# Rescheduling the second gate's modulation product and the expert-row fetches inside the value-GEMM loop

A Trainium2 kernel in Tile, reviewed for correctness before it was run.

## The reference

~~~python
import math
import jax
import jax.numpy as jnp
from jax import lax
import numpy as np
D_MODEL = 2048
BATCH = 1
SEQ = 512
DEPTH = 1
D_SSM = D_MODEL // 2
D_ATT = D_MODEL - D_SSM
SSM_HEADDIM = 64
SSM_HEADS = D_SSM // SSM_HEADDIM
SSM_GROUPS = 2
SSM_HPG = SSM_HEADS // SSM_GROUPS
SSM_STATE = 128
CONV_WIDTH = 4
CHUNK = 128
D_CONV = D_SSM + 2 * SSM_GROUPS * SSM_STATE
ATT_HEADDIM = 64
ATT_HEADS = D_ATT // ATT_HEADDIM
ATT_KV_HEADS = 2
ATT_QPK = ATT_HEADS // ATT_KV_HEADS
WINDOW = 128
D_KV = ATT_KV_HEADS * ATT_HEADDIM
PEER_HEADS = 8
PEER_KEYS = 128
PEER_EXPERTS = PEER_KEYS * PEER_KEYS
PEER_TOPK = 16
PEER_QDIM = 256
PEER_HALF = PEER_QDIM // 2
PEER_TOKEN_BLOCK = 128
N_MOD = 6
ALPHA = (2.0 * DEPTH) ** 0.25
BETA = (8.0 * DEPTH) ** -0.25
EPS = 1e-5
SPLIT_IDX = (D_SSM,
             D_SSM + D_CONV,
             D_SSM + D_CONV + SSM_HEADS,
             D_SSM + D_CONV + SSM_HEADS + D_ATT,
             D_SSM + D_CONV + SSM_HEADS + D_ATT + D_KV)
D_IN = SPLIT_IDX[-1] + D_KV
kernel_name = "hybrid_ssd_swa_peer_deepnorm_adaln"
def layer_norm(x, g, b):
    xf = x.astype(jnp.float32)
    mu = jnp.mean(xf, axis=-1, keepdims=True)
    var = jnp.mean(jnp.square(xf - mu), axis=-1, keepdims=True)
    return ((xf - mu) * lax.rsqrt(var + EPS) * g.astype(jnp.float32) + b.astype(jnp.float32)).astype(x.dtype)
def rms_norm(x, g):
    xf = x.astype(jnp.float32)
    return xf * lax.rsqrt(jnp.mean(jnp.square(xf), axis=-1, keepdims=True) + EPS) * g.astype(jnp.float32)
def causal_dwconv(x, w, b):
    out = lax.conv_general_dilated(
        x, w[:, None, :].astype(x.dtype), window_strides=(1,), padding=[(CONV_WIDTH - 1, 0)],
        dimension_numbers=('NWC', 'WIO', 'NWC'), feature_group_count=x.shape[-1])
    return out + b.astype(x.dtype)
def ssd_chunked(xh, dt, A, Bm, Cm):
    b, s = xh.shape[:2]
    nc = s // CHUNK
    xh = xh.reshape(b, nc, CHUNK, SSM_GROUPS, SSM_HPG, SSM_HEADDIM)
    dt = dt.reshape(b, nc, CHUNK, SSM_GROUPS, SSM_HPG)
    Bm = Bm.reshape(b, nc, CHUNK, SSM_GROUPS, SSM_STATE)
    Cm = Cm.reshape(b, nc, CHUNK, SSM_GROUPS, SSM_STATE)
    a_cum = jnp.cumsum(dt * A, axis=2)
    a_t = jnp.moveaxis(a_cum, 2, -1)
    seg = a_t[..., :, None] - a_t[..., None, :]
    causal = jnp.tril(jnp.ones((CHUNK, CHUNK), dtype=bool))
    decay = jnp.exp(jnp.where(causal, seg, -jnp.inf))
    cb = jnp.einsum('bclgn,bcsgn->bcgls', Cm, Bm)
    w = cb[:, :, :, None] * decay * jnp.moveaxis(dt, 2, -1)[..., None, :]
    y_diag = jnp.einsum('bcgrls,bcsgrp->bclgrp', w, xh)
    decay_to_end = jnp.exp(a_cum[:, :, -1:] - a_cum)
    states = jnp.einsum('bclgn,bclgr,bclgrp->bcgrpn', Bm, decay_to_end * dt, xh)
    chunk_decay = jnp.exp(a_cum[:, :, -1])
    def step(h, inp):
        st, dec = inp
        return dec[..., None, None] * h + st, h
    h0 = jnp.zeros((b, SSM_GROUPS, SSM_HPG, SSM_HEADDIM, SSM_STATE), jnp.float32)
    _, prev = lax.scan(step, h0, (jnp.moveaxis(states, 1, 0), jnp.moveaxis(chunk_decay, 1, 0)))
    prev = jnp.moveaxis(prev, 0, 1)
    y_off = jnp.einsum('bclgn,bcgrpn,bclgr->bclgrp', Cm, prev, jnp.exp(a_cum))
    return (y_diag + y_off).reshape(b, s, SSM_GROUPS, SSM_HPG, SSM_HEADDIM)
def sliding_window_sink_attention(q, k, v, sinks):
    f32 = jnp.float32
    b, s, _ = q.shape
    nb = s // WINDOW
    qh = q.astype(f32).reshape(b, nb, WINDOW, ATT_KV_HEADS, ATT_QPK, ATT_HEADDIM) * (ATT_HEADDIM ** -0.5)
    kh = k.astype(f32).reshape(b, nb, WINDOW, ATT_KV_HEADS, ATT_HEADDIM)
    vh = v.astype(f32).reshape(b, nb, WINDOW, ATT_KV_HEADS, ATT_HEADDIM)
    def with_prev(t):
        prev = jnp.concatenate([jnp.zeros_like(t[:, :1]), t[:, :-1]], axis=1)
        return jnp.concatenate([prev, t], axis=2)
    kb, vb = with_prev(kh), with_prev(vh)
    scores = jnp.einsum('bnqhrd,bnshd->bnhrqs', qh, kb)
    qi = jnp.arange(WINDOW)[:, None]
    kj = jnp.arange(2 * WINDOW)[None, :]
    dist = qi + WINDOW - kj
    band = (dist >= 0) & (dist < WINDOW)
    block_ids = jnp.arange(nb)[:, None, None]
    mask = band[None] & ((block_ids > 0) | (kj >= WINDOW)[None])
    scores = jnp.where(mask[None, :, None, None], scores, -jnp.inf)
    sink = sinks.astype(f32).reshape(ATT_KV_HEADS, ATT_QPK)[None, None, :, :, None, None]
    m = jnp.maximum(jnp.max(scores, axis=-1, keepdims=True), sink)
    p = jnp.exp(scores - m)
    denom = jnp.sum(p, axis=-1, keepdims=True) + jnp.exp(sink - m)
    o = jnp.einsum('bnhrqs,bnshd->bnqhrd', p / denom, vb)
    return o.reshape(b, s, D_ATT)
def hybrid_mixer(h, w_in, conv_w, conv_b, dt_bias, a_log, d_skip, ssm_norm_g, sinks, att_norm_g, w_out):
    f32 = jnp.float32
    b, s, _ = h.shape
    proj = h @ w_in
    z, xbc, dt_raw, q, k, v = jnp.split(proj, list(SPLIT_IDX), axis=-1)
    xbc = jax.nn.silu(causal_dwconv(xbc, conv_w, conv_b))
    xs, Bm, Cm = jnp.split(xbc, [D_SSM, D_SSM + SSM_GROUPS * SSM_STATE], axis=-1)
    dt = jax.nn.softplus(dt_raw.astype(f32) + dt_bias.astype(f32))
    A = -jnp.exp(a_log.astype(f32))
    xh = xs.astype(f32).reshape(b, s, SSM_GROUPS, SSM_HPG, SSM_HEADDIM)
    y = ssd_chunked(xh, dt.reshape(b, s, SSM_GROUPS, SSM_HPG), A.reshape(SSM_GROUPS, SSM_HPG),
                    Bm.astype(f32).reshape(b, s, SSM_GROUPS, SSM_STATE),
                    Cm.astype(f32).reshape(b, s, SSM_GROUPS, SSM_STATE))
    y = y + d_skip.astype(f32).reshape(SSM_GROUPS, SSM_HPG)[..., None] * xh
    y_ssd = rms_norm(y.reshape(b, s, D_SSM) * jax.nn.silu(z.astype(f32)), ssm_norm_g)
    y_att = rms_norm(sliding_window_sink_attention(q, k, v, sinks), att_norm_g)
    return jnp.concatenate([y_ssd, y_att], axis=-1).astype(h.dtype) @ w_out
def peer(h, w_q, sub_keys, u_tab, v_tab):
    f32 = jnp.float32
    b, s, d = h.shape
    blocks = h.reshape(-1, PEER_TOKEN_BLOCK, d)
    keys = sub_keys.astype(f32)
    def block(hb):
        t = hb.shape[0]
        q = (hb @ w_q).astype(f32).reshape(t, PEER_HEADS, 2, PEER_HALF)
        sc = jnp.einsum('thcd,hcnd->thcn', q, keys)
        val, idx = lax.top_k(sc, PEER_TOPK)
        cand = val[..., 0, :, None] + val[..., 1, None, :]
        cand_idx = idx[..., 0, :, None] * PEER_KEYS + idx[..., 1, None, :]
        best, pos = lax.top_k(cand.reshape(t, PEER_HEADS, PEER_TOPK * PEER_TOPK), PEER_TOPK)
        expert = jnp.take_along_axis(cand_idx.reshape(t, PEER_HEADS, PEER_TOPK * PEER_TOPK), pos, axis=-1)
        g = jax.nn.softmax(best, axis=-1)
        u = u_tab[expert]
        a = jnp.einsum('td,thkd->thk', hb, u)
        wgt = (g * jax.nn.gelu(a.astype(f32), approximate=False)).astype(hb.dtype)
        return jnp.einsum('thk,thkd->td', wgt, v_tab[expert])
    return lax.map(block, blocks).reshape(b, s, d)
def setup_inputs(seed: int = 0) -> dict:
    key = jax.random.key(seed)
    ks = jax.random.split(key, 24)
    f32 = jnp.float32
    L = DEPTH
    def nrm(k, shape, scale):
        return jax.random.normal(k, shape, f32) * scale
    x = nrm(ks[0], (BATCH, SEQ, D_MODEL), 1.0)
    c = nrm(ks[1], (BATCH, D_MODEL), 1.0)
    w_ada = nrm(ks[2], (L, D_MODEL, N_MOD * D_MODEL), 0.5 * D_MODEL ** -0.5)
    b_ada = nrm(ks[3], (L, N_MOD * D_MODEL), 0.01)
    w_in = nrm(ks[4], (L, D_MODEL, D_IN), D_MODEL ** -0.5)
    w_in = w_in.at[:, :, SPLIT_IDX[-1]:].multiply(BETA)
    conv_w = nrm(ks[5], (L, CONV_WIDTH, D_CONV), CONV_WIDTH ** -0.5)
    conv_b = nrm(ks[6], (L, D_CONV), 0.02)
    dt0 = jnp.exp(jax.random.uniform(ks[7], (L, SSM_HEADS), f32, math.log(1e-3), math.log(1e-1)))
    dt_bias = dt0 + jnp.log(-jnp.expm1(-dt0))
    a_log = jnp.log(jax.random.uniform(ks[8], (L, SSM_HEADS), f32, 1.0, 16.0))
    d_skip = 1.0 + nrm(ks[9], (L, SSM_HEADS), 0.02)
    ssm_norm_g = 1.0 + nrm(ks[10], (L, D_SSM), 0.02)
    attn_sinks = nrm(ks[11], (L, ATT_HEADS), 0.5)
    attn_norm_g = 1.0 + nrm(ks[12], (L, D_ATT), 0.02)
    w_out = nrm(ks[13], (L, D_SSM + D_ATT, D_MODEL), BETA * (D_SSM + D_ATT) ** -0.5)
    ln1_g = 1.0 + nrm(ks[14], (L, D_MODEL), 0.02)
    ln1_b = nrm(ks[15], (L, D_MODEL), 0.02)
    peer_w_q = nrm(ks[16], (L, D_MODEL, PEER_HEADS * PEER_QDIM), D_MODEL ** -0.5)
    peer_sub_keys = nrm(ks[17], (L, PEER_HEADS, 2, PEER_KEYS, PEER_HALF), PEER_HALF ** -0.5)
    peer_u = nrm(ks[18], (L, PEER_EXPERTS, D_MODEL), D_MODEL ** -0.5)
    peer_v = nrm(ks[19], (L, PEER_EXPERTS, D_MODEL), BETA)
    ln2_g = 1.0 + nrm(ks[20], (L, D_MODEL), 0.02)
    ln2_b = nrm(ks[21], (L, D_MODEL), 0.02)
    return {'x': x, 'c': c, 'w_ada': w_ada, 'b_ada': b_ada, 'w_in': w_in, 'conv_w': conv_w,
            'conv_b': conv_b, 'dt_bias': dt_bias, 'a_log': a_log, 'd_skip': d_skip,
            'ssm_norm_g': ssm_norm_g, 'attn_sinks': attn_sinks, 'attn_norm_g': attn_norm_g,
            'w_out': w_out, 'ln1_g': ln1_g, 'ln1_b': ln1_b, 'peer_w_q': peer_w_q,
            'peer_sub_keys': peer_sub_keys, 'peer_u': peer_u, 'peer_v': peer_v,
            'ln2_g': ln2_g, 'ln2_b': ln2_b}
def reference(x, c, w_ada, b_ada, w_in, conv_w, conv_b, dt_bias, a_log, d_skip, ssm_norm_g,
              attn_sinks, attn_norm_g, w_out, ln1_g, ln1_b, peer_w_q, peer_sub_keys, peer_u,
              peer_v, ln2_g, ln2_b):
    for l in range(DEPTH):
        mod = jax.nn.silu(c) @ w_ada[l] + b_ada[l]
        shift1, scale1, gate1, shift2, scale2, gate2 = [m[:, None, :] for m in jnp.split(mod, N_MOD, axis=-1)]
        h = x * (1.0 + scale1) + shift1
        y = hybrid_mixer(h, w_in[l], conv_w[l], conv_b[l], dt_bias[l], a_log[l], d_skip[l],
                         ssm_norm_g[l], attn_sinks[l], attn_norm_g[l], w_out[l])
        x = layer_norm(ALPHA * x + gate1 * y, ln1_g[l], ln1_b[l])
        h = x * (1.0 + scale2) + shift2
        y = peer(h, peer_w_q[l], peer_sub_keys[l], peer_u[l], peer_v[l])
        x = layer_norm(ALPHA * x + gate2 * y, ln2_g[l], ln2_b[l])
    return x
_first_inputs = setup_inputs
def setup_inputs(seed=0):
    import zlib
    import numpy as np
    out = dict(_first_inputs(seed))
    spreads = {}
    factors = {'b_ada': 4.423,
     'conv_b': 8.0,
     'd_skip': 8.0,
     'ssm_norm_g': 8.0,
     'attn_sinks': 8.0,
     'attn_norm_g': 8.0,
     'ln2_g': 2.875,
     'ln2_b': 2.765}
    for name, (base, spread) in spreads.items():
        noise = np.random.default_rng([zlib.crc32(name.encode()), seed]).standard_normal(out[name].shape)
        drawn = base * np.exp(spread * noise) if base else spread * noise
        out[name] = jnp.asarray(drawn.astype(out[name].dtype))
    for name, factor in factors.items():
        out[name] = (out[name] * factor).astype(out[name].dtype)
    return out
_narrow_inputs = setup_inputs
def setup_inputs(seed=0):
    out = dict(_narrow_inputs(seed))
    wider = {'d_skip': 4.18, 'ssm_norm_g': 4.71, 'attn_norm_g': 4.5, 'ln2_g': 3.23, 'ln2_b': 3.24}
    for name, times in wider.items():
        mean = out[name].mean()
        out[name] = (mean + times * (out[name] - mean)).astype(out[name].dtype)
    return out
_drawn_inputs = setup_inputs
def setup_inputs(seed=0):
    import zlib
    import numpy as np
    out = dict(_drawn_inputs(seed))
    spreads = {}
    factors = {}
    for name, (base, spread) in spreads.items():
        noise = np.random.default_rng([zlib.crc32(name.encode()), seed]).standard_normal(out[name].shape)
        drawn = base * np.exp(spread * noise) if base else spread * noise
        out[name] = jnp.asarray(drawn.astype(out[name].dtype))
    for name, factor in factors.items():
        out[name] = (out[name] * factor).astype(out[name].dtype)
    return out
~~~

## The kernel before

This version passed the check below.

Parts that the change does not touch are left out, as marked.

~~~python
import math
from contextlib import ExitStack, nullcontext
import numpy as np
import concourse.bass as bass
import concourse.tile as tile
from concourse import mybir
from concourse.masks import make_identity
F32 = mybir.dt.float32
F32R = mybir.dt.float32r
F16 = mybir.dt.float16
I32 = mybir.dt.int32
U32 = mybir.dt.uint32
AF = mybir.ActivationFunctionType
ALU = mybir.AluOpType
AX = mybir.AxisListType
PSUM = bass.MemoryType.PSUM
P = 128
S = 512
D = 2048
NK = D // P
NB = S // P
H = 16
ALPHA = 2.0 ** 0.25
EPS = 1e-5
NEG = -1.0e30
LOW = -3.0e38
WAVE = ((0, 4), (4, 4), (8, 4), (12, 2), (14, 2))
SHARE = (4, 4, 8, 8)
RATE_X = 2
RATE_Z = 2.5
RATE_S = 0.6
EARLY_Q = 6
TAIL = ((0, 1, 2), (0, 1), ())
G_SCALE = 32768.0
REST = 6
GB = 1
T0 = GB * P
ND = NB - GB
NT = S - T0
X = 32
XG = P // X
NU = NT - X
LENS = [16 // (r + 1) for r in range(8)]
NC = sum(LENS) + 8
U0 = 9
U1 = 112
C_C = 0
C_BADA = 16
C_CW = C_BADA + 64
C_CB = C_CW + 48
C_D = C_CB + 12
C_GS = C_D + 8
C_GA = C_GS + 8
C_L1G = C_GA + 8
C_L1B = C_L1G + 16
NCOL = C_L1B + 16
# ... lines 57 to 75 left out
class Tags:
    def __init__(self, pool, default=2, **bufs):
        self.pool, self.default, self.bufs, self.alias = pool, default, bufs, {}
    def tile(self, shape, dt, name, tag):
        tag = self.alias.get(tag, tag)
        return self.pool.tile(shape, dt, name=name, tag=tag, bufs=self.bufs.get(tag, self.default))
class Ring:
# ... lines 83 to 86 left out
    def tile(self, shape, dt, name, tag):
# ... lines 88 to 90 left out
        return pool.tile(shape, dt, name=name, tag=slot, bufs=1)
def body(ctx, tc, I, out, dbg=None):
    nc = tc.nc
    V, A, G, T = nc.vector, nc.scalar, nc.gpsimd, nc.tensor
    def dump(name, ap):
        if dbg is not None and name in dbg:
            nc.sync.dma_start(dbg[name], ap)
    ps = Ring()
    psp = ctx.enter_context(tc.tile_pool(name="psp", bufs=1, space=PSUM))
# ... lines 100 to 104 left out
    const = ctx.enter_context(tc.tile_pool(name="const", bufs=1))
    hp = ctx.enter_context(tc.tile_pool(name="hp", bufs=1))
    stp = ctx.enter_context(tc.tile_pool(name="stp", bufs=1))
    st = Ring()
    front = ExitStack()
    rawp = front.enter_context(tc.tile_pool(name="rawp", bufs=1))
# ... lines 111 to 114 left out
    cols = const.tile([P, NCOL], F32, name="cols")
    nc.sync.dma_start(cols, I["cols"])
    smallr = const.tile([P, 48], F32, name="smallr")
    nc.scalar.dma_start(smallr, I["small"].to_broadcast([P, 48]))
    ident = const.tile([P, P], F32, name="ident")
    make_identity(nc, ident)
    ones = const.tile([P, P], F32, name="ones")
    G.memset(ones, 1.0)
    triu = const.tile([P, P], F32, name="triu")
    G.affine_select(triu, ones, pattern=[[1, P]], compare_op=ALU.is_ge, fill=0.0, base=0, channel_multiplier=-1)
    iota = const.tile([P, P], F32, name="iota")
    G.iota(iota, pattern=[[1, P]], base=0, channel_multiplier=0, allow_small_or_imprecise_dtypes=True)
    iota16 = const.tile([P, P], F16, name="iota16")
    V.tensor_copy(iota16, iota)
    shift1 = const.tile([P, 16], F32, name="shift1")
    scale1 = const.tile([P, 16], F32, name="scale1")
    shift2 = const.tile([P, 16], F32, name="shift2")
    scale2 = const.tile([P, 16], F32, name="scale2")
    cs = const.tile([P, 16], F32, name="cs")
# ... lines 134 to 145 left out
    ct_ = const.tile([P, 16], F32, name="ct_")
    ch = const.tile([P, 16], F32, name="ch")
# ... lines 148 to 150 left out
    def split(st, raw, shape, tag, gain=None):
        hi = st.tile(shape, F32R, name="hi", tag=tag + "hi")
        lo = st.tile(shape, F32R, name="lo", tag=tag + "lo")
# ... lines 154 to 165 left out
    def rsq(pool, v, n, scale, tag):
        b = pool.tile([P, n], F32, name="rb", tag=tag + "b")
        t = pool.tile([P, n], F32, name="rt", tag=tag + "t")
        w = pool.tile([P, n], F32, name="rw", tag=tag + "w")
# ... lines 170 to 177 left out
    def ada(st, ps, ac, m, slot, dst, plus=None, pieces=((0, 1024), (1024, 1024)), n=1, tag="rawa"):
        for c0, w in pieces:
            acc = ac.tile([P, w], F32, name="acc", tag="ada")
            for k0 in range(0, 16, n):
                raw = st.tile([P, n, w], F32, name="wa", tag=tag)
                nc.sync.dma_start(raw, I["w_ada"][k0 * P:(k0 + n) * P, m * D + c0:m * D + c0 + w].rearrange(
                    "(k p) c -> p k c", p=P))
                for kt in range(k0, k0 + n):
                    with tc.issue_after(pace[0]):
                        if kt == 0:
                            V.tensor_scalar(acc, raw[:, 0, :], cs[:, 0:1], None, ALU.mult)
                        else:
                            V.scalar_tensor_tensor(acc, raw[:, kt - k0, :], cs[:, kt:kt + 1], acc, ALU.mult, ALU.add)
                    if n == 1 or kt % 2:
                        yield
            if plus is not None:
                pc = ps.tile([P, 512], F32, name="pc", tag="pc")
# ... lines 195 to 200 left out
            for j in range(w // 512):
                osl = slice(c0 + j * 512, c0 + (j + 1) * 512)
                row = ac.tile([1, 512], F32, name="grow", tag="pre")
                with tc.issue_after(pace[0]):
                    nc.scalar.dma_start(row, I["bg"][slot:slot + 1, osl])
                pc = ps.tile([P, 512], F32, name="pc", tag="pc")
# ... lines 207 to 212 left out
    pace = [None]
    def pump(gen, n):
        for _ in range(n):
            if next(gen, gen) is gen:
                return
    with ExitStack() as sa:
        mx = sa.enter_context(tc.tile_pool(name="mx", bufs=1))
        rt = Tags(sa.enter_context(tc.tile_pool(name="rt", bufs=2)), bT=1, cT=1, xdt=1, btok=1, cbm=1, hst=1, sc=1, sq=2, ada=1)
        win = I["w_in"]
        hhi = hp.tile([P, NK, S], F32R, name="hhi", tag="ahi")
        hlo = hp.tile([P, NK, S], F32R, name="hlo", tag="alo")
        turn = [0]
        def early(m, slot, dst, plus, d0, n):
            w, c0, step = n * P, d0 * P, 16 // n
            mv = SHARE[d0 // 4]
            acc = rt.tile([P, w], F32, name="acc", tag="ada")
            pc = ps.tile([P, 512], F32, name="pc", tag="pc")
            for k0 in range(0, NK, step):
                pool, tag = ((rt, "xdt"), (rt, "sc"), (mx, "ya0"), (mx, "ya1"))[turn[0] % 4]
                turn[0] += 1
                raw = pool.tile([P, step, w], F32, name="wa", tag=tag)
# ... lines 234 to 244 left out
            row = rt.tile([1, w], F32, name="erow", tag="pre")
# ... lines 246 to 254 left out
        def modulate(d0, n):
            for k in range(d0, d0 + n):
                xr = rt.tile([P, S], F32, name="xr", tag="t0")
# ... lines 258 to 260 left out
        def partgemm(src, ps_tile, k0, n, tag="raw"):
            raw = st.tile([P, n, P], F32, name="wi", tag=tag)
# ... lines 263 to 268 left out
        def colgemm(src, ps_tile, rate):
            for half in range(2):
                partgemm(src, ps_tile, half * 8, 8)
                due[0] += rate
                pump(rest, int(due[0]))
                due[0] -= int(due[0])
        def modrest():
# ... lines 276 to 280 left out
        yssd = mx.tile([P, 8, S], F32, name="yssd")
        hcw = mx.tile([P, 60], F32, name="hcw")
        V.tensor_scalar(hcw, cols[:, C_CW:C_CW + 60], 0.5, None, ALU.mult)
        def conv_silu(ci, pst, dst):
            pre = rt.tile([P, S + 3], F32, name="pre", tag="pre")
            G.memset(pre[:, 0:3], 0.0)
            A.copy(pre[:, 3:], pst)
            u = rt.tile([P, S], F32, name="cu", tag="t0")
# ... lines 289 to 291 left out
            th = rt.tile([P, S], F32, name="th", tag="t1")
# ... lines 293 to 295 left out
        def group_tiles(g):
            gt_["bT"] = rt.tile([P, S], F32, name="bT", tag="bT")
            gt_["cT"] = rt.tile([P, S], F32, name="cT", tag="cT")
            return [gt_["bT"], gt_["cT"]] + [yssd[:, g * 4 + j, :] for j in range(4)]
        dsts = group_tiles(0)
        kT = mx.tile([P, P + S], F32, name="kT")
# ... lines 302 to 305 left out
        wave = [ps.tile([P, 512], F32, name=f"pw{i}", tag=("acc", "acc", "s", "s", "po", "m", "m")[i]) for i in range(7)]
        for q, (d0, n) in enumerate(pieces):
            end = q + 1 == len(pieces)
            ahead = iter(()) if end else ada1(*pieces[q + 1])
            for i in range(7):
                partgemm(win[i if i < 6 else 12], wave[i], d0, n, ("raw", "rawa")[i % 2])
                pump(ahead, 1)
                if end and i < 6:
                    conv_silu(i, wave[i], dsts[i])
                elif end:
# ... lines 316 to 319 left out
        vtok = mx.tile([P, NB, P], F32, name="vtok")
        dt = mx.tile([P, NB, H], F32, name="dt")
        pv = [ps.tile([P, 512], F32, name=f"pv{b}", tag="ssmm"[b]) for b in range(NB)]
        for qd in range(4):
            raw = st.tile([P, 4, 256], F32, name="wv", tag="raw")
# ... lines 325 to 334 left out
        sp = [mx.tile([P, NB, H], F32, name=f"sp{i}") for i in range(4)]
# ... lines 336 to 349 left out
        an = mx.tile([P, H], F32, name="an")
        A.activation(an, smallr[:, H:2 * H], AF.Exp)
        da = mx.tile([P, NB, H], F32, name="da")
        V.scalar_tensor_tensor(da, dt, -1.0, an[:, None, :].to_broadcast([P, NB, H]), ALU.mult, ALU.mult)
        acol = mx.tile([P, NB, H], F32, name="acol")
        dte = mx.tile([P, NB, H], F32, name="dte")
        cd = mx.tile([P, NB, H], F32, name="cd")
        daf = da.rearrange("p c h -> p (c h)")
        pc = ps.tile([P, 512], F32, name="pc", tag="m")
# ... lines 359 to 365 left out
        pr = ps.tile([P, 512], F32, name="pr", tag="m")
        for b in range(NB):
            T.matmul(pr[:H, b * P:(b + 1) * P], da[:, b, :], triu, start=True, stop=True)
        asplit = mx.tile([P, S], F32R, name="asplit")
        pick = mx.tile([P, H], F32R, name="pick")
# ... lines 371 to 375 left out
        def ssd_tokens(i):
            g = ssd["g"]
            src = ssd["bT"] if i == 0 else yssd[:, g * 4 + i - 2, :]
            pt = ps.tile([P, 512], F32, name="pt", tag="m")
            for b in range(NB):
                T.transpose(pt[:, b * P:(b + 1) * P], src[:, b * P:(b + 1) * P], ident)
            if i == 0:
                btok, cbm = ssd["btok"], ssd["cbm"]
                V.tensor_copy(btok.rearrange("p c n -> p (c n)"), pt)
                pcb = ps.tile([P, 512], F32, name="pcb", tag="m")
# ... lines 386 to 396 left out
        def ssd_begin(g, bT, cT):
            ssd.update(g=g, bT=bT, cT=cT)
            ssd["xdt"] = rt.tile([P, NB, S], F32, name="xdt", tag="xdt")
            ssd["btok"] = rt.tile([P, NB, P], F32, name="btok", tag="btok")
            ssd["cbm"] = rt.tile([P, NB, P], F32, name="cbm", tag="cbm")
            ssd["hst"] = rt.tile([P, 3, S], F32, name="hst", tag="hst")
        def ssd_states():
            g, xdt, hst = ssd["g"], ssd["xdt"], ssd["hst"]
            for b in range(NB - 1):
                xd = rt.tile([P, S], F32, name="xd", tag="t0")
                V.tensor_tensor(xd.rearrange("p (r q) -> p r q", q=64), xdt[:, b, :].rearrange("p (r q) -> p r q", q=64),
                                dte[:, b, g * 8:g * 8 + 8].unsqueeze(2).to_broadcast([P, 8, 64]), ALU.mult)
                pst = ps.tile([P, 512], F32, name="pst", tag="m")
# ... lines 410 to 412 left out
                else:
                    hm = rt.tile([P, S], F32, name="hm", tag="t1")
# ... lines 415 to 418 left out
        def ssd_heads(j):
            g, xdt, hst, cbm, cT = ssd["g"], ssd["xdt"], ssd["hst"], ssd["cbm"], ssd["cT"]
            py = ps.tile([P, 512], F32, name="py", tag="po")
            for r in range(2):
                h = g * 8 + j * 2 + r
                pa = ps.tile([P, 512], F32, name="par", tag="s")
                T.matmul(pa, pick[:48, h:h + 1].to_broadcast([48, P]), asplit[:48, :], start=True, stop=True)
                e = rt.tile([P, S], F32, name="e", tag="e")
# ... lines 427 to 430 left out
                ct = rt.tile([P, 3 * P], F32, name="ct", tag="ct")
# ... lines 432 to 446 left out
        for n, i in enumerate((2, 3, 4, 5, 0, 1)):
            if n == 4:
                dsts = group_tiles(1)
            pa = ps.tile([P, 512], F32, name="pa", tag="acc")
# ... lines 451 to 454 left out
        ya = [mx.tile([P, 4, S], F32, name=f"ya{i}", tag=f"ya{i}") for i in range(2)]
        yatt = [ya[i // 4][:, i % 4, :] for i in range(8)]
        mask = mx.tile([P, 2, 256], F32, name="mask")
# ... lines 458 to 462 left out
        rsum = mx.tile([P, 8], F32, name="rsum")
        sums = {0: [], 4: []}
        def square_sum(c, y):
            n = len(sums[c])
            sq = mx.tile([P, S], F32, name="sqa", tag=f"sqa{c}") if n == 0 else rt.tile([P, S], F32, name="sq", tag="sq")
# ... lines 468 to 471 left out
            if n == 7:
                pc = ps.tile([P, 512], F32, name="pq", tag="m")
# ... lines 474 to 479 left out
        def scores(i):
            pa = ps.tile([P, 512], F32, name="pa", tag="acc")
            colgemm(win[13 + i], pa, RATE_Z)
            q = rt.tile([P, S], F32, name="q", tag="t1")
            A.copy(q, pa)
            sc = rt.tile([P, NB, 2, 256], F32, name="sc", tag="xdt" if i % 2 else "sc")
            for b0 in (0, 2):
                pS = [ps.tile([P, 512], F32, name=f"pS{r}", tag="s") for r in range(2)]
# ... lines 488 to 496 left out
            mm = rt.tile([P, NB, 2], F32, name="mm", tag="mm")
# ... lines 498 to 500 left out
            es = rt.tile([P, NB, 2], F32, name="es", tag="es")
# ... lines 502 to 504 left out
            sm = rt.tile([P, NB, 2], F32, name="sm", tag="sm")
# ... lines 506 to 512 left out
        def values(i):
            sc, sm = probs.pop(i)
            po = ps.tile([P, 512], F32, name="po", tag="po")
            for b in range(NB):
                pp = ps.tile([P, 512], F32, name="pp", tag="m")
                for r in range(2):
                    V.tensor_scalar(sc[:, b, r, :], sc[:, b, r, :], sm[:, b, r:r + 1], None, ALU.mult)
                    for kb in range(2):
                        if b == 0 and kb == 0:
                            continue
                        T.transpose(pp[:, (r * 2 + kb) * P:(r * 2 + kb + 1) * P], sc[:, b, r, kb * P:(kb + 1) * P], ident)
                pT = rt.tile([P, 4, P], F32, name="pT", tag="e")
# ... lines 525 to 537 left out
        def gate(i):
            pa = ps.tile([P, 512], F32, name="pa", tag="acc")
            colgemm(win[21 + i], pa, RATE_Z)
            zh = rt.tile([P, S], F32, name="zh", tag="t0")
            th = rt.tile([P, S], F32, name="zt", tag="t1")
# ... lines 543 to 565 left out
        rms = const.tile([P, 8], F32, name="rms")
# ... lines 567 to 575 left out
    def colgemm2(src, ps_tile, c0, c1=S, whole=True):
        if whole:
            both = st.tile([P, NK, P], F32, name="wu", tag="raw8")
            nc.sync.dma_start(both, src)
        for half in range(2):
            if whole:
                raw = both[:, half * 8:half * 8 + 8, :]
            else:
                raw = st.tile([P, 8, P], F32, name="wu", tag="raw")
# ... lines 585 to 592 left out
    with ExitStack() as sb:
        xb = sb.enter_context(tc.tile_pool(name="xb", bufs=1))
        rt = Tags(sb.enter_context(tc.tile_pool(name="rtB", bufs=2)), t1=5, ada=1)
        g1 = xb.tile([P, D], F32, name="g1")
        xres = xb.tile([P, NB, D], F32, name="xres")
        stats = xb.tile([P, NB, 4, 6], F32, name="stats")
        mv = xb.tile([P, NB, 2], F32, name="mv")
        st.slots["rawa"] = [(xb, "ra0"), (xb, "ra1")]
        gc = xb.tile([P, 16], F32, name="gc")
        bc = xb.tile([P, 16], F32, name="bc")
        hx = xb.tile([X, D], F32, name="hx")
        hf = xb.tile([P, D], F32, name="hf")
        shifting = ada(st, ps, rt, 3, 2, shift2, 0.0, ((1024, 1024),))
        def queries(hc):
            if hc % 2 == 0:
                early_q.append(ps.tile([P, 512], F32, name="pq", tag="acc"))
            at = hc % 2 * 2 * P
            colgemm2(I["w_q"][hc], early_q[-1][:, at:at + 2 * P], 0, 2 * P, False)
        def norm1(b):
# ... lines 612 to 614 left out
            for q in range(4):
                xq = xres[:, b, q * 512:(q + 1) * 512]
                V.tensor_scalar(xq, xq, mv[:, b, 0:1], rs[:, 0:1], ALU.subtract, ALU.mult)
                pt = ps.tile([P, 512], F32, name="pt", tag="m")
                for k in range(4):
                    T.transpose(pt[:, k * P:(k + 1) * P], xres[:, b, (q * 4 + k) * P:(q * 4 + k + 1) * P], ident)
                hT = rt.tile([P, 4, P], F32, name="hT", tag="hT")
# ... lines 622 to 632 left out
                if b < GB:
                    pb = ps.tile([P, 512], F32, name="pb", tag="m")
# ... lines 635 to 637 left out
                if b == NB - 1:
                    pb = ps.tile([P, 512], F32, name="pb", tag="m")
# ... lines 640 to 647 left out
        for tbs, dc in [(t, d) for t in ((0, 1), (2, 3)) for d in range(4)]:
            dsl = slice(dc * 512, (dc + 1) * 512)
            t1 = {}
            for half in (1, 0):
                pa = {b: ps.tile([P, 512], F32, name=f"po{b}", tag="acc") for b in tbs}
                for q in range(4):
                    raw = st.tile([P, 2, 512], F32, name="wo", tag="raw")
                    nc.sync.dma_start(raw, I["w_out"][dc, half * 2 + q // 2][:, q % 2 * 2:q % 2 * 2 + 2, :])
                    hi, lo, ins = split(st, raw, [P, 2, 512], "w")
                    pace[0] = ins.ins
                    for b in tbs:
                        sl = slice(b * P, (b + 1) * P)
                        for k in range(2):
                            kk = (1 - half) * 8 + q * 2 + k
                            mm3(pa[b], hhi[:, kk, sl], hlo[:, kk, sl], hi[:, k, :], lo[:, k, :],
                                q == 0 and k == 0, q == 3 and k == 1)
                    if dc or tbs[0]:
                        due[0] += RATE_S
                        pump(shifting, int(due[0]))
                        due[0] -= int(due[0])
                if tbs[0] and dc == 3 and half == 0:
                    for hc in range(EARLY_Q):
                        queries(hc)
# ... lines 671 to 675 left out
                for b in tbs:
                    if half == 1:
                        t1[b] = rt.tile([P, 512], F32, name="t1", tag="t1")
# ... lines 679 to 682 left out
                    V.scalar_tensor_tensor(xres[:, b, dsl], xres[:, b, dsl], ALPHA, t1[b], ALU.mult, ALU.add)
                    V.bn_stats(stats[:, b, dc, :], xres[:, b, dsl])
                    if dc == 3 and b >= 2:
                        norm1(b)
            if tbs[0] and dc == 0:
                run(shifting)
                V.tensor_tensor(gc, cols[:, C_L1G:C_L1G + 16], scale2, ALU.mult)
                V.tensor_tensor(bc, cols[:, C_L1B:C_L1B + 16], scale2, ALU.mult)
                V.tensor_tensor(bc, bc, shift2, ALU.add)
                norm1(0)
            if tbs[0] and dc == 1:
                norm1(1)
    front.close()
    stq = ctx.enter_context(tc.tile_pool(name="stq", bufs=1))
# ... lines 697 to 699 left out
    keep = ctx.enter_context(tc.tile_pool(name="keep", bufs=1))
    h2t = keep.tile([P, D], F32, name="h2t")
    exi = keep.tile([P, P], I32, name="exi")
    adot = keep.tile([P, P], F32, name="adot")
    gw0 = keep.tile([P, P], F32, name="gw0")
    exx = keep.tile([P, X], I32, name="exx")
    gwx = keep.tile([P, X], F32, name="gwx")
    adx = keep.tile([P, X], F32, name="adx")
    yg = Tags(ctx.enter_context(tc.tile_pool(name="yg", bufs=1)), row=3, gl=2)
    pending, count, gacc = [], [0], h2t
    ROWS = X + 2 * P
# ... lines 711 to 732 left out
    def spread_x():
        wx = rt.tile([X, P], F32, name="wx", tag="gf0")
        nc.gpsimd.dma_start(wx.rearrange("t (q r) -> t q r", q=XG), wxs.rearrange("q t r -> t q r"))
        m = rt.tile([X, 4], F32, name="mx", tag="gsm")
# ... lines 737 to 744 left out
    def fetch(pace, after, lag):
# ... lines 746 to 753 left out
        row = yg.tile([P, D], F32, name="row", tag="row")
# ... lines 755 to 760 left out
    with ExitStack() as sc_:
        sel = sc_.enter_context(tc.tile_pool(name="sel", bufs=1))
        rt = Tags(sc_.enter_context(tc.tile_pool(name="rtC", bufs=2)), best=1, pos=1, gsm=1, pf=1, eq=1, cand=1, s2=1, gq=1, oj=4,
                  qT=3, gb=1, tr0=1, tr1=1, tr2=1, gf0=1, gf1=1, gf2=1)
        rt.alias = {"ada": "gq", "pre": "qT", "oi": "qT", "keyT": "oj", "o1": "oj", "pu": "oj"}
        vals = sel.tile([P, NB, 16, 16], F32, name="vals")
        idx = sel.tile([P, NB, 16, 16], F32, name="idx")
        def top16(dv, di, src, n):
            s2 = rt.tile([P, P], F32, name="s2", tag="s2")
# ... lines 770 to 777 left out
        for n in range(2):
            r = yg.tile([P, D], F32, name="lrow", tag="row")
            nc.gpsimd.dma_start(r, I["rows"][n:n + 1, :].to_broadcast([P, D]))
            lrow.append(r)
        for b in range(NB):
            xr = yg.tile([P, D], F32, name="xr", tag="row")
# ... lines 784 to 787 left out
        for hc in range(16):
            pa = ps.tile([P, 512], F32, name="pa", tag="acc")
            c0 = 2 * P if hc < EARLY_Q else 0
            colgemm2(I["w_q"][hc], pa[:, c0:], c0)
            keyT = rt.tile([P, P], F32, name="keyT", tag="keyT")
            nc.scalar.dma_start(keyT, I["keysT"][:, hc, :])
            qT = rt.tile([P, S], F32, name="qT", tag="qT")
# ... lines 795 to 797 left out
            pS = ps.tile([P, 512], F32, name="pS", tag="m")
            iu = rt.tile([P, NB, 16], U32, name="iu", tag="iu")
# ... lines 800 to 806 left out
        gw = sel.tile([P, NB, P], F32, name="gw")
        isel = sel.tile([P, NB, P], F32, name="isel")
        jsel = sel.tile([P, NB, P], F32, name="jsel")
# ... lines 810 to 821 left out
        def second_topk(b):
            vv = vals[:, b, :, :].rearrange("p (h c) k -> p h c k", c=2)
            ii = idx[:, b, :, :].rearrange("p (h c) k -> p h c k", c=2)
            best = rt.tile([P, 8, 16], F32, name="best", tag="best")
            pos = rt.tile([P, 8, 16], U32, name="pos", tag="pos")
            cand = rt.tile([P, 8, NC], F32, name="cand", tag="cand")
# ... lines 828 to 831 left out
            code = rt.tile([P, 8, NC], F32, name="code", tag="cand")
            pairs(code, ii, float(P))
            pf = rt.tile([P, 8, 16], F32, name="pf", tag="pf")
            V.tensor_copy(pf, pos)
            yield
            for h in range(8):
                eq = rt.tile([P, 16, NC], F32, name="eq", tag="eq")
# ... lines 839 to 843 left out
            ex = exi if b < GB else rt.tile([P, P], I32, name="ex", tag="pu")
            V.tensor_copy(ex, jsel[:, b, :])
            if b >= GB:
                pu = rt.tile([P, P], I32, name="pu", tag="pu")
                V.tensor_scalar(pu, ex, 7, None, ALU.logical_shift_right)
                V.tensor_copy(isel[:, b, :], pu)
                pu = rt.tile([P, P], I32, name="pu", tag="pu")
# ... lines 851 to 855 left out
            sm = rt.tile([P, 8], F32, name="gsm", tag="gsm")
# ... lines 857 to 864 left out
        def build_g(b):
            tr = []
            for n, src in enumerate((isel, jsel, gw)):
                pt = ps.tile([P, 512], F32, name="ptg", tag="m")
                T.transpose(pt[:, :P], src[:, b, :], ident)
                t = rt.tile([P, P], F32, name=f"tr{n}", tag=f"tr{n}")
# ... lines 871 to 875 left out
            g16 = rt.tile([P, P], F16, name="g16", tag="gb")
            ghi = rt.tile([P, P], F32, name="ghi", tag="gf0")
# ... lines 878 to 882 left out
            def onehots(k):
                oj = rt.tile([P, 2, P], F16, name="oj", tag="oj")
                oi = rt.tile([P, 2, 2, P], F16, name="oi", tag="oi")
# ... lines 886 to 891 left out
                return oj, oi
            def gather(k, oj, oi, pg):
                for tt in range(2):
                    for n in range(2):
                        T.matmul(pg[:, (k % 2 * 2 + tt) * P:(k % 2 * 2 + tt + 1) * P], oj[:, tt, :], oi[:, tt, n, :],
                                 start=n == 0, stop=n == 1)
            def keep_g(k, pg):
                t4 = k // 2
                if t4 % 8 == 0:
                    gq[0] = rt.tile([P, P, 32], F32, name="gq", tag="gq")
                A.activation(gq[0][:, :, t4 % 8 * 4:t4 % 8 * 4 + 4], pg.rearrange("p (t i) -> p i t", t=4), AF.Copy,
                             scale=1.0 / G_SCALE)
                if t4 % 8 == 7:
                    nc.scalar.dma_start(gds[(b - GB) * 4 + t4 // 8].rearrange("j g x -> j (g x)"),
                                        gq[0].rearrange("p i t -> p (i t)"))
            hot, pgs = {}, {}
            for k in range(64 + 2):
                if k < 64:
                    hot[k] = onehots(k)
                if 0 <= k - 1 < 64:
                    if (k - 1) % 2 == 0:
                        pg = ps.tile([P, 512], F32, name="pg", tag="m")
                    gather(k - 1, *hot.pop(k - 1), pg)
                    pgs[k - 1] = pg
                if k >= 2 and (k - 2) % 2 == 1:
                    keep_g(k - 2, pgs.pop(k - 2))
                yield
                if k % 16 == 1 and 16 < k < 64:
                    for _ in range(REST):
                        yield
        def dense_u(i):
            pa = ps.tile([P, 512], F32, name="pa", tag="acc")
            hl = colgemm2(I["uT"][i], pa[:, :NU], T0, T0 + NU)
            gl = yg.tile([P, NU], F32, name="gl", tag="gl")
            A.activation(gl, pa[:, :NU], AF.Gelu)
            nc.scalar.dma_start(gas[i], gl)
            return hl
        choose = [second_topk(b) for b in range(NB)]
        build = [build_g(b) for b in range(GB, NB)]
        plan = make_plan()
        for i in range(U1):
            hl = dense_u(i)
            for kind, b, n in plan[i]:
                pump(choose[b] if kind == "c" else build[b - GB], n)
            if i >= U0:
                for _ in range(1 + (i % 3 == 2)):
                    fetch(hl[1].bitcast(F32)[:, 0, 0:1], hl[2].ins, 1)
        for gen in choose + build:
            run(gen)
    with ExitStack() as sv:
        rt = Tags(sv.enter_context(tc.tile_pool(name="rtD", bufs=2)), ada=1, pre=1)
        wv = sv.enter_context(tc.tile_pool(name="wv", bufs=1))
        wp3 = wv.tile([P, 2, 4, NT], F32R, name="wp3")
        fst = wv.tile([P, NB, 4, 6], F32, name="fst")
        fmv = wv.tile([P, NB, 2], F32, name="fmv")
        slots = [wp3]
        top = wv.tile([P, X], F32, name="top")
        nc.gpsimd.dma_start(top, mxs.to_broadcast([P, X]))
        held = {}
        def bring(gi, after):
            with tc.issue_after(after):
                bring_(gi)
        def bring_(gi):
            w = rt.tile([P, 4, NT], F32, name="w", tag="w")
            A.copy(w[:, :, NU:], top[:, None, :].to_broadcast([P, 4, X]))
            nc.scalar.dma_start(w[:, :, :NU], gas[gi * 4:gi * 4 + 4].rearrange("i j t -> j i t"))
            gt = rt.tile([P, NT // 32, 4, 32], F32, name="gt", tag="gt")
            nc.scalar.dma_start(gt.rearrange("p q i t -> p q (i t)"), gds[:, :, gi, :].rearrange("q j x -> j q x"))
            held[gi] = w, gt
        def weights(gi):
            w, gt = held.pop(gi)
            wr = w.rearrange("p i (q t) -> p q i t", t=32)
            V.tensor_tensor(wr, wr, gt, ALU.mult)
            wp = slots[gi % 3]
            split_into(wp[:, 0], wp[:, 1], w)
            return wp
        def finish(b, y, spread):
            V.bn_aggr(fmv[:, b, :], fst[:, b, :, :])
            q = rsq(rt, fmv[:, b, 1:2], 1, 1.0, "f")
            if spread:
                nm = rt.tile([P, 1], F32, name="nm", tag="nm")
                V.scalar_tensor_tensor(nm, fmv[:, b, 0:1], -1.0, q[:, 0:1], ALU.mult, ALU.mult)
            for hf in range(4):
                sl = slice(hf * 512, (hf + 1) * 512)
                if hf in spread:
                    A.activation(y[:, sl], y[:, sl], AF.Identity, scale=q[:, 0:1], bias=nm[:, 0:1])
                    G.tensor_tensor(y[:, sl], y[:, sl], l2g[:, sl], ALU.mult)
                    G.tensor_tensor(y[:, sl], y[:, sl], l2b[:, sl], ALU.add)
                else:
                    V.scalar_tensor_tensor(y[:, sl], y[:, sl], fmv[:, b, 0:1], l2g[:, sl], ALU.subtract, ALU.mult)
                    V.scalar_tensor_tensor(y[:, sl], y[:, sl], q[:, 0:1], l2b[:, sl], ALU.mult, ALU.add)
                eng = nc.sync if hf % 2 else nc.scalar
                eng.dma_start(out[b * P:(b + 1) * P, sl], y[:, sl])
        def big(src):
            r = yg.tile([P, D], F32, name="big", tag="row")
            nc.scalar.dma_start(r, src)
            return r
        ws = {}
        for i in range(U1, P):
            hl = dense_u(i)
            for _ in range(1 + (i % 3 == 2)):
                fetch(hl[1].bitcast(F32)[:, 0, 0:1], hl[2].ins, 1)
            if i == P - 8:
                bring(0, hl[2].ins)
            if i == P - 6:
                bring(1, hl[2].ins)
            if i == P - 4:
                ws[0] = weights(0)
            if i == P - 2:
                bring(2, hl[2].ins)
        yacc = hp.tile([P, NB, D], F32, name="yacc", tag="ahi")
        l2g = yacc[:, ND, :]
        wpr = hp.tile([P, 2, 2, 4, NT], F32R, name="wpr", tag="alo")
        slots += [wpr[:, 0], wpr[:, 1]]
        nc.scalar.dma_start(l2g, I["rows"][2:3, :].to_broadcast([P, D]))
        ws[1] = weights(1)
        bring(3, hl[2].ins)
        g2 = None
        gate2 = ada(st, ps, rt, 5, 1, g2s, pieces=tuple((c0, 512) for c0 in range(0, D, 512)), n=4, tag="raw8")
        for sg in range(16):
            last = sg == 15
            for dc in range(4):
                dsl = slice(dc * 512, (dc + 1) * 512)
                pa = [ps.tile([P, 512], F32, name=f"pv{b}", tag="acc") for b in range(ND)]
                final = last and dc == 3
                hls = []
                for part in range(2):
                    gi = sg * 2 + part
                    hl = []
                    both = st.tile([P, 4, 512], F32, name="wvv", tag="raw8")
                    nc.sync.dma_start(both, I["vT"][gi, dc])
                    for n in range(2):
                        raw = both[:, 2 * n:2 * n + 2, :]
                        if final and part + n == 2:
                            hi = rt.tile([P, 2, 512], F32R, name="hi", tag="w")
                            lo = rt.tile([P, 2, 512], F32R, name="lo", tag="gt")
                            hl.append((hi, lo, split_into(hi, lo, raw)))
                        else:
                            hl.append(split(st, raw, [P, 2, 512], "w"))
                    hls += hl
                    if final:
                        continue
                    for b in range(ND):
                        sl = slice(b * P, (b + 1) * P)
                        for i in range(4):
                            hi, lo = hl[i // 2][:2]
                            mm3(pa[b], ws[gi][:, 0, i, sl], ws[gi][:, 1, i, sl], hi[:, i % 2, :], lo[:, i % 2, :],
                                part == 0 and i == 0, part == 1 and i == 3)
                    if sg < 15 and (dc, part) in ((1, 1), (3, 1)) and sg * 2 + 4 + dc // 2 < 32:
                        bring(sg * 2 + 4 + dc // 2, hl[1][2].ins)
                    if not last and (dc, part) in ((1, 0), (3, 0)):
                        nx = sg * 2 + 2 + dc // 2
                        ws[nx] = weights(nx)
                    if sg > 1 and part == 0:
                        pace[0] = hl[1][2].ins
                        pump(gate2, 1)
                    if sg < 14:
                        for n in range(1 + (part + dc == 4 or (sg % 4, dc, part) == (0, 1, 0))):
                            fetch(hl[n][1].bitcast(F32)[:, 0, 0:1], hl[1][2].ins, 1)
                done = [None]
                for b in range(ND):
                    if final:
                        sl = slice(b * P, (b + 1) * P)
                        for i in range(8):
                            w, (hi, lo) = ws[sg * 2 + i // 4], hls[i // 2][:2]
                            with tc.issue_after(done[0]) if done[0] else nullcontext():
                                ins = mm3(pa[b], w[:, 0, i % 4, sl], w[:, 1, i % 4, sl], hi[:, i % 2, :], lo[:, i % 2, :],
                                          i == 0, i == 7)
                        done[0] = ins.ins
                    ya = yacc[:, b, dsl]
                    if sg == 0:
                        A.copy(ya, pa[b])
                        continue
                    if last:
                        t = rt.tile([P, 512], F32, name="tl", tag="lrow")
                        V.tensor_tensor(t, pa[b], g2[:, dsl], ALU.mult)
                        V.tensor_tensor(ya, ya, t, ALU.add)
                        V.bn_stats(fst[:, GB + b, dc, :], ya)
                        if dc == 3:
                            finish(GB + b, yacc[:, b, :], TAIL[b])
                        continue
                    V.tensor_tensor(ya, ya, pa[b], ALU.add)
                    if sg == 14:
                        r = rt.tile([P, 512], F32, name="rs", tag="lrow")
                        with tc.issue_after(hls[0][2].ins):
                            nc.scalar.dma_start(r, resid[GB + b, :, dsl])
                        V.tensor_tensor(ya, ya, g2[:, dsl], ALU.mult)
                        V.scalar_tensor_tensor(ya, r, ALPHA, ya, ALU.mult, ALU.add)
            if sg == 13:
                while pending or count[0] < ROWS:
                    fetch(hl[1][1].bitcast(F32)[:, 0, 0:1], hl[1][2].ins, 1)
                g2 = big(g2s[0:1, :].to_broadcast([P, D]))
                l2b = big(I["rows"][3:4, :].to_broadcast([P, D]))
                r = big(resid[0])
                for dc in range(4):
                    dsl = slice(dc * 512, (dc + 1) * 512)
                    V.tensor_tensor(gacc[:, dsl], gacc[:, dsl], g2[:, dsl], ALU.mult)
                    V.scalar_tensor_tensor(gacc[:, dsl], r[:, dsl], ALPHA, gacc[:, dsl], ALU.mult, ALU.add)
                    V.bn_stats(fst[:, 0, dc, :], gacc[:, dsl])
                finish(0, gacc, ())
def host(inputs):
    f = lambda n: np.asarray(inputs[n])
    x = f("x")[0]
    cs = np.ascontiguousarray
    colv = lambda v: v.reshape(-1, P).T
    w = f("w_in")[0]
    z, xbc, dtw, q, k, v = np.split(w, [1024, 2560, 2576, 3600, 3728], axis=1)
    perm = np.concatenate([np.r_[i * 64:(i + 1) * 64, (8 + i) * 64:(9 + i) * 64] for i in range(8)])
    order = []
    for g in range(2):
        order += [np.arange(1024 + g * 128, 1152 + g * 128), np.arange(1280 + g * 128, 1408 + g * 128)]
        order += [np.arange((g * 4 + j) * 128, (g * 4 + j + 1) * 128) for j in range(4)]
    xo = np.concatenate(order)
    wi = np.concatenate([xbc[:, xo], k, q[:, perm], z], axis=1)
    wi = wi.reshape(NK, P, 29, P).transpose(2, 1, 0, 3)
    wvdt = np.concatenate([v, dtw, np.zeros((D, 112), w.dtype)], axis=1).reshape(NK, P, 256).transpose(1, 0, 2)
    ba = f("b_ada")[0].reshape(6, D)
    cw = f("conv_w")[0][:, xo].reshape(4, 12, P).transpose(2, 1, 0).reshape(P, 48)
    cols = np.concatenate([
        colv(f("c")[0]), colv(ba[0]), colv(ba[1]), colv(ba[3]), colv(ba[4]), cw, colv(f("conv_b")[0][xo]),
        colv(np.repeat(f("d_skip")[0], 64)), colv(f("ssm_norm_g")[0]), colv(f("attn_norm_g")[0][perm]),
        colv(f("ln1_g")[0]), colv(f("ln1_b")[0])], axis=1)
    sinks = f("attn_sinks")[0].reshape(2, 8).T.reshape(-1)
    wo = f("w_out")[0]
    wo = np.concatenate([wo[:1024], wo[1024:][perm]], axis=0)
    wo = wo.reshape(4, 4, P, 4, 512).transpose(3, 0, 2, 1, 4)
    u, vt = f("peer_u")[0], f("peer_v")[0]
    a = {
        "x": x,
        "xT": x.T.reshape(NK, P, S).transpose(1, 0, 2),
        "cols": cols,
        "small": np.concatenate([f("dt_bias")[0], f("a_log")[0], sinks])[None, :],
        "w_ada": f("w_ada")[0],
        "bg": np.stack([ba[2], ba[5]]),
        "w_in": wi,
        "w_vdt": wvdt,
        "w_out": wo,
        "rows": np.stack([f("ln1_g")[0], f("ln1_b")[0], f("ln2_g")[0], f("ln2_b")[0]]),
        "w_q": f("peer_w_q")[0].reshape(NK, P, 16, P).transpose(2, 1, 0, 3),
        "keysT": f("peer_sub_keys")[0].reshape(16, P, P).transpose(2, 0, 1),
        "uT": u.reshape(P, P, NK, P).transpose(0, 3, 2, 1),
        "vT": vt.reshape(32, 4, P, 4, 512).transpose(0, 3, 2, 1, 4),
    }
    if GB:
        a["u"] = u
        a["v"] = vt
    return {n: cs(t) for n, t in a.items()}
def kernel(**inputs):
    import concourse.bacc as bacc
    from concourse.bass_utils import run_bass_kernel_spmd
    nc = bacc.Bacc("TRN2", target_bir_lowering=False, num_devices=1)
    arrays = host(inputs)
    aps = {n: nc.dram_tensor(n, t.shape, mybir.dt.from_np(t.dtype), kind="ExternalInput").ap()
           for n, t in arrays.items()}
    out = nc.dram_tensor("out", (S, D), F32, kind="ExternalOutput").ap()
    with tile.TileContext(nc, schedule_with_timeline_sim=True) as tc:
        with ExitStack() as ctx:
            body(ctx, tc, aps, out)
    r = run_bass_kernel_spmd(nc, [arrays], core_ids=[0])
    return r.results[0]["out"].reshape(1, S, D)
~~~

## The change

The change moves the streamed computation of the second gate (`gate2`, a matrix-vector product over `w_ada` that ends in the DRAM row `g2s`) out of most of the value loop and into supergroups 12 and 13, at two steps per weight part. The earlier supergroups are left to the expert-row fetches, which get one extra fetch in every supergroup so that they finish sooner. Vector-engine and DMA work should then spread more evenly, with the gate ready when the epilogue begins after `sg == 13`.

~~~diff
--- before.py
+++ after.py
@@ -1041,13 +1041,13 @@
                         bring(sg * 2 + 4 + dc // 2, hl[1][2].ins)
                     if not last and (dc, part) in ((1, 0), (3, 0)):
                         nx = sg * 2 + 2 + dc // 2
                         ws[nx] = weights(nx)
-                    if sg > 1 and part == 0:
+                    if sg > 11:
                         pace[0] = hl[1][2].ins
-                        pump(gate2, 1)
+                        pump(gate2, 2)
                     if sg < 14:
-                        for n in range(1 + (part + dc == 4 or (sg % 4, dc, part) == (0, 1, 0))):
+                        for n in range(1 + (part + dc == 4 or (dc, part) == (1, 0))):
                             fetch(hl[n][1].bitcast(F32)[:, 0, 0:1], hl[1][2].ins, 1)
                 done = [None]
                 for b in range(ND):
                     if final:
~~~

## The check

The check is the build for the chip, then a run in the instruction-level simulator with its race detector on. The run must end, and the outputs must be finite and agree with the reference within bounds. The ways it can end:

A. it passes
B. a data race: two accesses to the same memory (SBUF, PSUM or DRAM) that nothing orders, a PSUM bank conflict among them
C. a semaphore race: a wait that different increments can meet, or an increment or clear that is not ordered with a wait and can change what the wait sees
D. deadlock or hang: instructions wait on each other for ever, whether the build finds the cycle, the simulator stops, or the run times out
E. NaN or inf turns up in an output or on the way
F. wrong values: finite, but they differ from the reference by more than the check allows
G. a read of memory that was never written or still holds another tile's data, or an access out of bounds
H. the build refuses the kernel: no space, an operand or instruction that the hardware rules do not allow, or a check of the builder such as low-precision accumulation
I. the chip stops the program with an error

## The review, before the run

The edit changes only when work is traced. The risk therefore lies in the generator's step count against its consumer, the fetch total, and slot order.

**1. `gate2` steps against the read of `g2s` (least trust).** The generator is `ada(..., 5, 1, g2s, pieces=` four pieces of 512 `, n=4, tag="raw8")`.
- Each piece runs `kt` from 0 to 15 and yields on `if n == 1 or kt % 2: yield`. That is 8 yields per piece and 32 over four pieces.
- The yield after `kt == 15` comes before the piece's tail. The tail fetches the `bg` row, takes `pc`, and in the omitted lines can only finish the row and store it to `dst`.
- The tails of pieces 0 to 2 run on the `next` that opens the following piece. Piece 3's tail needs a 33rd `next`, or more if the omitted lines also yield.

The old schedule gave one step for each `dc` from `sg = 2`. That is 12 × 4 = 48 steps by the end of `sg == 13`, comfortably above 33.

The new schedule gives `pump(gate2, 2)` for `sg > 11`, both parts. That is 2 supergroups × 4 `dc` × 2 parts × 2 = 32 steps by the same point. The generator is then suspended at its last yield, with `acc` complete but columns 1536–2047 of `g2s` not stored.

The consumer follows directly: `g2 = big(g2s[0:1, :].to_broadcast([P, D]))`. It reads all 2048 columns. No `run(gate2)` comes before it; that block drains only the fetches. The 33rd step comes at `sg == 14, dc == 0, part == 0`, after the read in program order. Tile can only make that store wait for the earlier read, so it cannot supply the missing value. This is an ordered stale read and not a race.

**2. What the read returns.** The last quarter of `g2s` has no earlier writer in the visible code. Never-written memory holds NaN in the simulator.
- `V.tensor_tensor(gacc[:, dsl], gacc[:, dsl], g2[:, dsl], ALU.mult)` at `dc == 3` makes NaN.
- `bn_stats`, `bn_aggr` and `finish(0, gacc, ())` spread it across each row of block 0.
- The `sg == 14` and `last` multiplications by `g2[:, dsl]` do the same to the other blocks.

If the simulator names the DMA's unwritten source first, the letter is G. If scratch DRAM reads as zero, the result is finite and wrong, which is F.

**3. Fetch count.** `ROWS = X + 2 * P` = 288.
- The dense phase, `i` = 9 to 127, makes 119 + 39 = 158 calls.
- The old loop made 14 × 9 + 4 = 130, exactly 288 together. The new loop makes 14 × 10 = 140, so 298.
- The 288th call now falls at the end of `sg == 12`, and ten surplus calls fall in `sg == 13`.
- `while pending or count[0] < ROWS` already calls `fetch` with all rows issued, so a guard on the count must exist. Calls with `pending` also empty are new, and those lines are omitted. A small build risk remains.

**4. Slots and deadlock.** One `pump(gate2, 2)` now covers one `raw8` tile from load to last use. That interleaves more simply with `both` than before. `acc` (tag `ada`, one buffer) is taken only after the previous tail. `pace[0] = hl[1][2].ins` is already traced. No cycle found.

**5. `row` ring.** It has three buffers. The drain loop empties `pending` before `g2`, `l2b` and `r` take them. Safe.

**6. PSUM, layouts, dtypes.** The `acc` and `pc` tags, matmul start/stop flags and float32r splits are untouched. `hl[n][1]` with `n` in 0 to 1 stays within the two entries of `hl`. Safe.

**7. Index range.** `pump` stops when the generator ends, so the extra steps in `sg` 14 and 15 do nothing after the late tail. That tail's store is also never read again.

The schedule is one step short, and everything after it is multiplied by the unwritten quarter.

Chances: A 5%, B 3%, C 1%, D 3%, E 48%, G 28%, F 8%, H 4%, I 0%.

Forecast: E.

## The result

The version produced NaN or inf.

~~~text
NonfiniteError: g2s_95 has 65536 nan elements, 25%
~~~

## The repair

A later version passed the same check. Against the failing version:

~~~diff
--- before.py
+++ after.py
@@ -1074,18 +1074,19 @@
                     if sg == 14:
                         r = rt.tile([P, 512], F32, name="rs", tag="lrow")
                         with tc.issue_after(hls[0][2].ins):
                             nc.scalar.dma_start(r, resid[GB + b, :, dsl])
                         V.tensor_tensor(ya, ya, g2[:, dsl], ALU.mult)
                         V.scalar_tensor_tensor(ya, r, ALPHA, ya, ALU.mult, ALU.add)
             if sg == 13:
                 while pending or count[0] < ROWS:
                     fetch(hl[1][1].bitcast(F32)[:, 0, 0:1], hl[1][2].ins, 1)
+                run(gate2)
                 g2 = big(g2s[0:1, :].to_broadcast([P, D]))
                 l2b = big(I["rows"][3:4, :].to_broadcast([P, D]))
                 r = big(resid[0])
                 for dc in range(4):
                     dsl = slice(dc * 512, (dc + 1) * 512)
                     V.tensor_tensor(gacc[:, dsl], gacc[:, dsl], g2[:, dsl], ALU.mult)
                     V.scalar_tensor_tensor(gacc[:, dsl], r[:, dsl], ALPHA, gacc[:, dsl], ALU.mult, ALU.add)
                     V.bn_stats(fst[:, 0, dc, :], gacc[:, dsl])
                 finish(0, gacc, ())
~~~

## Why

**The fault.** The change moved the trips that drive a generator and left it one step short of finishing before its result is read. The lines are `if sg > 11:` and `pump(gate2, 2)`. The reader they no longer satisfy is `g2 = big(g2s[0:1, :].to_broadcast([P, D]))`, under `if sg == 13:`.

**Steps needed.** `gate2` runs `ada` over four pieces of 512 columns with `n=4`. The line `if n == 1 or kt % 2:` yields at each odd `kt`, eight times per piece and 32 times in all. A piece's result is finished only after its last yield, in the tail that takes `row` and `pc` and ends in lines left out. The next `next` call runs that tail. The ninth call therefore finishes piece 0, the 17th piece 1, the 25th piece 2, and a 33rd is needed for piece 3.

**Steps given.** Before the change, one step came for each `dc` from `sg` 2 to 13: 12 × 4 = 48. After it, only `sg` 12 and 13 count: 2 × 4 × 2 parts × 2 = 32. The generator stops at its last yield with `acc` summed for columns 1536 to 2047 and that quarter of `g2s` not written. The missing step is traced at `sg` 14, `dc` 0, `part` 0. That store comes after the read in program order, so ordering it against the read cannot supply the value.

**The message.** `65536 nan elements, 25%` is 128 × 512 out of 128 × 2048. That is one piece of four over the 128 partitions of the broadcast read. The simulator fills unwritten memory with NaN, and the name `g2s_95` places the NaN in the gate buffer itself, ahead of any arithmetic on `g2`.

**The repair.** The single added line, `run(gate2)`, stands before the read. It exhausts the generator, as `run(shifting)` does earlier in the kernel, so the last tail and its store precede the load in program order. The dependency from that store to the load then follows from the traced order. This cures the fault, since the data is now produced before use. It also makes the read independent of the number of steps pumped before it. Any later `pump(gate2, 2)` finds the generator exhausted and returns at once.

**What has nothing to do with it.** The repair is the only difference from the failing version, so the new fetch condition `(dc, part) == (1, 0)` is still there and the later version passes. By count, fetch calls ahead of the drain loop rose from 288 to 298 against `ROWS` = 288, and the ten added calls did no harm in that run. The pump lines, which are part of the fault, are also left as they were; the drain makes up the step they lack.

**Not settled.** Lines 195 to 200 and 207 to 212 of `ada` are left out. If they held a further yield per piece, the exact shortfall would differ. With 32 steps, three finished pieces and one unfinished would still be the outcome, so the 25% alone does not fix the step count. Starting the pumping one supergroup earlier (`sg > 10`, 48 steps) should also suffice by the visible count, but it was not run. No timing is shown for either version.

## On a chip

Yes, it would do harm: by the code's order the load of `g2s` takes whatever bytes stood in columns 1536 to 2047, and no error need be raised. The wrong gate values enter the `bn_stats` of every row, so the final layer norm carries them into all columns of the output. This rests on the code; no chip run is shown.

## The review in hindsight

The review found the fault and chose the letter that came. The deciding step was counting the generator's resumptions: 8 yields × 4 pieces = 32, with the last tail needing a 33rd, against 2 × 4 × 2 × 2 = 32 pumps before the read. It then checked that no `run(gate2)` stood before the consumer, which is the line the repair adds.

It described the NaN as made at `V.tensor_tensor(gacc[:, dsl], gacc[:, dsl], g2[:, dsl], ALU.mult)` for `dc == 3`. The tool reported it earlier, in `g2s` itself. The review did allow for the source being named first, but expected letter G in that case. The report on the source came under E.

Its doubt about the surplus fetch calls was reasonable with `fetch` left out. The passing repair keeps those calls, which closes it.

## What to carry to other kernels

When work is written as a generator and pumped from a loop, recount the resumptions whenever the pump's condition or amount changes, and add one for code that stands after the last yield. Compare that total with the steps given before the first reader of the result, not with the steps in the whole loop. Drain the generator explicitly before that reader: automatic dependency tracking orders a store traced after the load, but cannot make it supply the value.
